# A change to a kernel

A Trainium2 kernel in raw Bass. Each change is traced through the code before it is run; then its result is given, and at the end why.

## The inputs

From the reference program:

~~~python
D_MODEL = 1024
BATCH = 1
SEQ = 512
DEPTH = 1
RET_HEADS = 4
RET_DV = D_MODEL // RET_HEADS
RET_DK = RET_DV // 2
RET_QK = RET_HEADS * RET_DK
RET_V = RET_HEADS * RET_DV
RET_CHUNK = 128
ROPE_BASE = 10000.0
CONV_WIDTH = D_MODEL
CONV_KERNEL = 31
PEER_HEADS = 8
PEER_DKEY = 256
PEER_NKEYS = 128
PEER_EXPERTS = PEER_NKEYS * PEER_NKEYS
PEER_TOPK = 16
PEER_BLOCK = 128
EPS = 1e-6
N_ADA = 6
kernel_name = "hybrid_retention_conformer_peer_block"
_drawn_inputs = setup_inputs
def setup_inputs(seed: int = 0) -> dict:
    key = jax.random.key(seed)
    ks = jax.random.split(key, 24)
    f32 = jnp.float32
    L = DEPTH
    n_in = 2 * RET_QK + 2 * RET_V + 2 * CONV_WIDTH + 2 * D_MODEL
    def nrm(k, shape, scale):
        return jax.random.normal(k, shape, f32) * scale
    def gain(k, shape):
        return 1.0 + 0.02 * jax.random.normal(k, shape, f32)
    x = jax.random.normal(ks[0], (BATCH, SEQ, D_MODEL), f32)
    c = jax.random.normal(ks[1], (BATCH, D_MODEL), f32)
    offsets = jax.random.randint(ks[2], (BATCH, 1), 0, 4096, dtype=jnp.int32)
    positions = (offsets + jnp.arange(SEQ, dtype=jnp.int32)[None, :]).astype(jnp.int32)
    return {
        "x": x,
        "c": c,
        "positions": positions,
        "w_ada": nrm(ks[3], (L, D_MODEL, N_ADA * D_MODEL), 0.5 * D_MODEL ** -0.5),
        "b_ada": nrm(ks[4], (L, N_ADA * D_MODEL), 0.01),
        "norm_mix_gain": gain(ks[5], (L, D_MODEL)),
        "w_in": nrm(ks[6], (L, D_MODEL, n_in), D_MODEL ** -0.5),
        "ret_gn_gain": gain(ks[7], (L, RET_V)),
        "w_dw": nrm(ks[8], (L, CONV_KERNEL, 1, CONV_WIDTH), CONV_KERNEL ** -0.5),
        "b_dw": nrm(ks[9], (L, CONV_WIDTH), 0.01),
        "conv_ln_gain": gain(ks[10], (L, CONV_WIDTH)),
        "conv_ln_bias": nrm(ks[11], (L, CONV_WIDTH), 0.01),
        "w_pw2": nrm(ks[12], (L, CONV_WIDTH, D_MODEL), CONV_WIDTH ** -0.5),
        "w_out": nrm(ks[13], (L, D_MODEL, D_MODEL), D_MODEL ** -0.5),
        "norm_ffn_gain": gain(ks[14], (L, D_MODEL)),
        "w_peer_q": nrm(ks[15], (L, D_MODEL, PEER_HEADS * PEER_DKEY), D_MODEL ** -0.5),
        "peer_subkeys1": nrm(ks[16], (L, PEER_NKEYS, PEER_DKEY // 2), (PEER_DKEY // 2) ** -0.5),
        "peer_subkeys2": nrm(ks[17], (L, PEER_NKEYS, PEER_DKEY // 2), (PEER_DKEY // 2) ** -0.5),
        "peer_u": nrm(ks[18], (L, PEER_EXPERTS, D_MODEL), D_MODEL ** -0.5),
        "peer_v": nrm(ks[19], (L, PEER_EXPERTS, D_MODEL), PEER_TOPK ** -0.5),
        "final_norm_gain": gain(ks[20], (D_MODEL,)),
    }
def setup_inputs(seed=0):
    import zlib
    import numpy as np
    out = dict(_drawn_inputs(seed))
    spreads = {}
    factors = {'b_ada': 6.718,
     'norm_mix_gain': 8.0,
     'ret_gn_gain': 22.319,
     'b_dw': 64.0,
     'conv_ln_gain': 64.0,
     'conv_ln_bias': 200.0,
     'norm_ffn_gain': 63.156,
     'final_norm_gain': 27.342}
    for name, (base, spread) in spreads.items():
        noise = np.random.default_rng([zlib.crc32(name.encode()), seed]).standard_normal(out[name].shape)
        drawn = base * np.exp(spread * noise) if base else spread * noise
        out[name] = __import__('jax').numpy.asarray(drawn.astype(out[name].dtype))
    for name, factor in factors.items():
        out[name] = (out[name] * factor).astype(out[name].dtype)
    return out
~~~

## The kernel

This version passes the check below. Parts that the changes do not touch are left out, as marked.

~~~python
from contextlib import ExitStack
import numpy as np
import concourse.bass as bass
from concourse import mybir
ALU = mybir.AluOpType
ACT = mybir.ActivationFunctionType
F32 = mybir.dt.float32
F32R = mybir.dt.float32r
U32 = mybir.dt.uint32
I32 = mybir.dt.int32
AX_X = mybir.AxisListType.X
P = 128
KB = 1024
EPS = 1e-6
ROPE_BASE = 10000.0
RET_HEADS = 4
PEER_HEADS = 8
TOPK = 16
# ... lines 19 to 38 left out
class Steps:
    def __init__(self, eng, sem):
        self.eng, self.sem, self.n, self.var, self.per = eng, sem, 0, None, 0
    def inc(self, instruction):
        instruction.then_inc(self.sem, 1)
        self.n += 1
# ... lines 45 to 54 left out
    def loop(self, var, per):
        self.var, self.per, self.start = var, per, self.n
    def end(self, rounds):
        assert self.n == self.start + self.per, (self.n - self.start, self.per)
        self.n, self.var = self.start + self.per * rounds, None
def block_program(nc, x, c, positions, w_ada, b_ada, norm_mix_gain, w_in, ret_gn_gain, w_dw, b_dw,
                  conv_ln_gain, conv_ln_bias, w_pw2, w_out, norm_ffn_gain, w_peer_q, peer_subkeys1,
                  peer_subkeys2, peer_u, peer_uT, peer_v, final_norm_gain, tables, out):
    T, D = x.shape[1], x.shape[2]
    NB = T // P
    KD = D // P
    HU = KD // 2
    NC = 512
    TAPS = w_dw.shape[1]
    PAD = TAPS - 1
    TAPS_FIRST = 10
    NKEYS, DHALF = peer_subkeys1.shape[1], peer_subkeys1.shape[2]
    DKEY = 2 * DHALF
    DV = D // RET_HEADS
    QKV = 2 * RET_HEADS * P
    TILES = peer_uT.shape[0]
    ND = NB - 1
    TD = ND * P
    GT = 8
    GROUPS = TD // GT
    GB = P // GT
    TB = 20
    PIECES = 8
    RAW = 4
    W_TILE = 64
    NPAIR = PEER_HEADS * TOPK
    NG = 3
# ... lines 87 to 89 left out
    HEAD_TILES = W_TILE // PEER_HEADS
    U_USES = (G_BODY // 2 + 1, G_BODY // 2)
    assert NB == 4 and KD == 8 and DHALF == P and NKEYS == P and DV == 2 * P and PEER_HEADS * TOPK == P and TILES == NKEYS
    with ExitStack() as ctx:
        def sem(name):
            return ctx.enter_context(nc.semaphore(name))
        def at(name, shape, offset, dt=F32):
            return nc.alloc_sbuf_tensor_at(name, shape, dt, offset=16 * KB + 512 + offset)[:]
        R = [i * 16 * KB for i in range(7)] + [113 * KB, 129 * KB]
# ... lines 99 to 106 stand in the diff
        x1 = at("x1", [P, NB, D], R[2])
        ada_w = at("ada_w", [P, 2, 2 * D], R[3])
        val = at("val", [P, NB, D], R[3])
# ... lines 110 to 120 left out
        conv = at("conv", [P, KD, T], R[7])
# ... lines 122 to 129 left out
        tile_raw = [at(f"tile_raw{n}", [P, KD, P], R[3] + 4 * n * KB) for n in range(2)]
        tile_raw += [at(f"tile_raw{n}", [P, KD, T], R[n - 2])[:, :, TD:T] for n in range(2, RAW)]
        def by_k(tile):
            return tile.rearrange("p (k e) -> p k e", k=KD)
        tile_hi = at("tile_hi", [P, 2, D], W + 32 * KB, F32R)
        gathered = [at(f"gathered{n}", [P, D], o) for n, o in enumerate(
            (W + 28 * KB, W + 40 * KB, W + 44 * KB, R[3] + 8 * KB, W + 52 * KB, W + 48 * KB))]
        scores = at("scores", [P, 2 * PEER_HEADS, T], R[4])
        stage = at("stage", [P, NKEYS, P], R[4])
        acts_in, routes_in = (at(n, [P, RAW, TD], R[4] + 6 * i * KB) for i, n in enumerate(("acts_in", "routes_in")))
        weighted = at("weighted", [P, 2, TD], R[4] + 12 * KB)
        wt_hi, wt_lo = (at(n, [P, 2, TD], R[4] + (16 + 4 * i) * KB, F32R) for i, n in enumerate(("wt_hi", "wt_lo")))
        out_buf = at("out_buf", [P, NB, D], R[4] + 24 * KB)
# ... lines 143 to 146 left out
        dots = at("dots", [P, NPAIR], R[8] + 11 * KB)
        dots_now = at("dots_now", [P, NG], R[8] + 11 * KB + 512)
        queryT = at("queryT", [P, 4, T], R[6] + 16 * KB)
# ... lines 150 to 156 stand in the diff
        def placer(start, end):
            state = [start]
            def place(name, shape, dt=F32):
# ... lines 160 to 166 left out
        squares = at("squares", [P, 2, T], W + 48 * KB)
        NT = 2 * RET_HEADS * P + P + P // 2 + P
        tab = place("tab", [P, NT])
        ones = place("ones", [P, P])
        colsT = place("colsT", [P, KD, TAPS + 3])
# ... lines 172 to 183 left out
        vals = place("vals", [P, 2, NB, TOPK])
        idx_u = place("idx_u", [P, 2, NB, TOPK], U32)
        idx_f = place("idx_f", [P, 2, NB, TOPK])
# ... lines 187 to 198 left out
        acts_dram = nc.dram_tensor("acts_dram", [TILES, P, TD], F32, kind="Internal").ap()
        routes_dram = nc.dram_tensor("routes_dram", [TILES, P, TD], F32, kind="Internal").ap()
        ps = ctx.enter_context(nc.psum_tensor("ps", [P, 8, NC], F32))
        tab_in, c_in, x_loaded, b_ada_in, pos_in = (sem(n) for n in ("tab_in", "c_in", "x_loaded", "b_ada_in", "pos_in"))
        cols_in, sub_in, row_in, x_again = (sem(n) for n in ("cols_in", "sub_in", "row_in", "x_again"))
        ada_in = [sem("ada_in0"), sem("ada_in1")]
        w_loaded = [sem("w_loaded0"), sem("w_loaded1")]
        tile_loaded = [sem(f"tile_loaded{i}") for i in range(RAW)]
        weighted_in = [sem(f"weighted_in{i}") for i in range(RAW)]
        zeroed, silu_c, ada_used = sem("zeroed"), sem("silu_c"), sem("ada_used")
        w_high, w_low, half_done = sem("w_high"), sem("w_low"), sem("half_done")
        bank_ready = sem("bank_ready")
        bank_free = [sem(f"bank_free{i}") for i in range(4)]
        job_ready = sem("job_ready")
        job_free = [sem(f"job_free{i}") for i in range(4)]
        dve_steps, conv_steps = sem("dve_steps"), sem("conv_steps")
        sumsq, var_ready, std_ready = sem("sumsq"), sem("var_ready"), sem("std_ready")
        tokens_ready, high_ready = sem("tokens_ready"), sem("high_ready")
        gate_written, gain_applied, row_used = sem("gate_written"), sem("gain_applied"), sem("row_used")
        glu_zero, angles, sines, rotated = sem("glu_zero"), sem("angles"), sem("sines"), sem("rotated")
# ... lines 219 to 225 stand in the diff
        stage_written = sem("stage_written")
        tile_high, tile_low, tile_used = sem("tile_high"), sem("tile_low"), sem("tile_used")
        acts_ready = sem("acts_ready")
        acts_written = [sem("acts_written0"), sem("acts_written1")]
        g_loaded = [sem(f"g_loaded{i}") for i in range(2 * NG)]
        g_free = [sem(f"g_free{i}") for i in range(2 * NG)]
        heads_found, index_copied, dots_done, dots_gelu = (
            sem(n) for n in ("heads_found", "index_copied", "dots_done", "dots_gelu"))
        wt_ready, wt_high, wt_low = sem("wt_ready"), sem("wt_high"), sem("wt_low")
# ... lines 235 to 244 stand in the diff
        def job_bank(*job):
            return ps[:, 4 + JOB[job] % 4, :]
        def job_may_start(pe, *job):
            if JOB[job] >= 4:
                pe.wait_ge(job_free[JOB[job] % 4], JOB[job] // 4)
        def job_is_ready(eng, *job):
            eng.wait_ge(job_ready, JOB[job] + 1)
        def job_freed(*job):
            return job_free[JOB[job] % 4]
        def job_is_read(eng, *job):
            eng.wait_ge(job_free[JOB[job] % 4], JOB[job] // 4 + 1)
        GLU_COL = QKV + 2 * D
        N_GLU, N_TOK = 2 * D // NC, (w_in.shape[2] - 2 * D) // NC
        N_LOW = GLU_COL // NC
        PW = 1 + N_GLU + N_TOK
# ... lines 260 to 272 left out
        def _(sp):
# ... lines 274 to 277 left out
            def ada_unit(a):
                part, j = divmod(a, KD)
                if a >= 2:
                    sp.wait_ge(ada_used, a - 1)
                sp.dma_start(ada_w[:, a % 2], w_ada_v[:, j, part * 2 * D:(part + 1) * 2 * D]).then_inc(ada_in[a % 2], 16)
            sp.dma_start(cond, c.rearrange("a (p j) -> p (a j)", j=KD)).then_inc(c_in, 16)
# ... lines 284 to 294 left out
            with sp.Fori(0, N_TOK - N_LOW) as ch:
                for half in range(2):
                    weight_unit(w_in_v, ch * NC + (GLU_COL + 2 * D), ch * 2 + (2 * (N_GLU + N_LOW) + half), half)
            for n, view in enumerate((w_pw_v, w_out_v)):
                for ch in range(D // NC):
# ... lines 300 to 306 stand in the diff
                    weight_unit(w_q_v, ch * NC, ch * 2 + (2 * (WQ - 1) + half), half)
            def load_tile(table, tile, raw, n, first=False):
                if not first:
                    sp.wait_ge(tile_low, n - (RAW - 1))
                sp.dma_start(tile_raw[raw], table[tile]).then_inc(tile_loaded[raw], 16)
            def write_acts(n, slot):
                sp.wait_ge(acts_ready, n + 1)
                sp.dma_start(acts_dram[n], acts[:, slot]).then_inc(acts_written[slot], 16)
# ... lines 315 to 317 left out
            sp.wait_ge(scores_ready, 4 * (N_WQ - 1) + 1)
            for raw in range(2, RAW):
                load_tile(peer_uT, raw, raw, raw, first=True)
            with sp.Fori(0, TILES // RAW - 1) as four:
                for j in range(RAW):
# ... lines 323 to 346 stand in the diff
                sp.wait_ge(out_ready, b + 1)
                sp.dma_start(out_v[:, b], out_buf[:, b]).then_inc(out_written, 16)
            sp.wait_ge(out_written, 16 * NB)
        @block.gpsimd
        def _(pool):
# ... lines 352 to 354 left out
            pool.memset(ones, 1.0).then_inc(zeroed, 1)
            pool.memset(glu[:, :, 0:PAD], 0.0).then_inc(glu_zero, 1)
            def low_part(u, half):
                pool.wait_ge(w_high, u + 1)
                pool.tensor_tensor(w_lo[:, half], w_raw[:, half], w_hi[:, half].bitcast(F32),
                                   ALU.subtract).then_inc(w_low, 1)
# ... lines 361 to 365 left out
            for ch in range(GATE_R, WQ):
# ... lines 367 to 374 left out
                if ch == GATE_C:
                    pool.wait_ge(row_in, 32)
                    for b in range(NB):
                        bank_is_read(pool, GATE_C - 1, b)
                        pool.tensor_tensor(ret_gate[:, b], ret_gate[:, b], row, ALU.mult).then_inc(gain_applied, 1)
# ... lines 380 to 382 left out
            def tile_low_part(n, raw):
                pool.wait_ge(tile_high, n + 1)
                pool.tensor_tensor(by_k(tile_lo[:, raw % 2]), tile_raw[raw], by_k(tile_hi[:, raw % 2].bitcast(F32)),
                                   ALU.subtract).then_inc(tile_low, 1)
# ... lines 387 to 391 left out
                                        ).then_inc(g_loaded[slot], 16)
            def u_round(r, buf, use, tile, raw, slots=NG, first=False):
                for slot in range(slots if not first else 0):
                    wait_apart(pool, g_loaded[buf * NG + slot], use * 16, glu_zero)
                pool.tensor_copy(expert_u[:, buf, 0:slots], experts[:, bass.ds(r * NG, slots)]).then_inc(index_copied, 1)
                tile_low_part(tile, raw)
                wait_apart(pool, index_copied, r + 1, glu_zero)
                for slot in range(slots):
                    if slot == 1:
                        tile_low_part(tile + 1, raw + 1)
                    gather(peer_u[0], buf * NG + slot, expert_u[:, buf, slot:slot + 1], None if first else use)
            def head_tiles(h, first=False):
                rounds_at = 0 if first else HEAD_TILES - 4
                for j in range(0, HEAD_TILES, 2):
                    tile = h * HEAD_TILES + j
                    if j == rounds_at:
                        wait_apart(pool, heads_found, h + 1, glu_zero)
                    if 0 <= j - rounds_at < 4:
                        buf = (j - rounds_at) // 2
# ... lines 411 to 438 left out
        def _(act):
# ... lines 440 to 467 left out
            def square_root(n, dst, src):
                act.wait_ge(var_ready, n)
                act.activation(dst, src, ACT.Sqrt).then_inc(std_ready, 1)
# ... lines 471 to 491 left out
            for ch in range(1, PW):
                weight_high(ch + 1, 0)
                k = ch - 1 - N_GLU
                for i in range(4):
# ... lines 496 to 513 left out
                    if ch == GATE_R and i == 0:
                        act.wait_ge(rotated, NB)
                    if branch and ch > GATE_R:
# ... lines 517 to 522 stand in the diff
                        act.activation(mod[:, i // 2, i % 2 * NC:i % 2 * NC + NC], job_bank("ada", i),
                                       ACT.Copy).then_inc(job_freed("ada", i), 1)
                    act.wait_ge(row_used, 1)
                    act.dma_start(row, ret_gn_gain[0].partition_broadcast(P)).then_inc(row_in, 16)
# ... lines 527 to 532 stand in the diff
                act.activation((kT if half else qT)[:, :, b * P:(b + 1) * P],
# ... lines 534 to 558 stand in the diff
            act.wait_ge(gain_applied, NB)
            job_is_ready(act, "var", 0)
            act.dma_start(row, norm_ffn_gain[0].partition_broadcast(P)).then_inc(row_in, 16)
# ... lines 562 to 568 left out
            for b in range(NB):
                act.wait_ge(x1_ready, (D // NC - 1) * NB + b + 1)
                act.activation(retn[:, b], x1[:, b], ACT.Square, accum_out=n_s[:, b:b + 1]).then_inc(sumsq, 1)
# ... lines 572 to 598 left out
            def tile_split(n, raw, use):
# ... lines 600 to 602 left out
                act.activation(by_k(tile_hi[:, raw % 2]), tile_raw[raw], ACT.Copy).then_inc(tile_high, 1)
            def expert_gelu(n, slot, first=False):
                act.wait_ge(tile_used, n + 1)
                if not first:
                    act.wait_ge(acts_written[slot], (n - slot) * 8)
# ... lines 608 to 610 left out
            def tile_step(four, j, first=False):
                split_ahead(four, j)
                expert_gelu(four * RAW + j, j % 2, first)
# ... lines 614 to 618 left out
                ins.then_inc(routes_staged, 1)
            for n in range(2):
                tile_split(n, n, 0)
            score_copy(N_WQ - 1)
            for j in range(RAW):
                tile_step(0, j, first=j < 2)
            with act.Fori(1, W_TILE // RAW) as four:
                for j in range(RAW):
                    tile_step(four, j)
            act.wait_ge(exp_in, 1)
            weights = pairs[:, WT].rearrange("p b n -> p (b n)")
            act.activation(weights, weights, ACT.Exp).then_inc(exp_ready, 1)
            def routes_block(b, first=False):
                with act.Fori(0, GB // RAW) as i:
                    for j in range(RAW):
                        tile_step(i + b * (TB // RAW) + W_TILE // RAW, j)
                        if j == 0 and not first:
                            act.wait_ge(stage_written, b * (16 * PIECES))
# ... lines 637 to 652 left out
            def weighted_split(m, slot):
                act.wait_ge(wt_ready, m + 1)
                act.activation(wt_hi[:, slot], weighted[:, slot], ACT.Copy).then_inc(wt_high, 1)
# ... lines 656 to 659 left out
            with act.Fori(0, TILES // RAW - 1) as four:
                for j in range(RAW):
                    split_ahead(four + TILES // RAW, j)
                    weighted_split(four * RAW + (j + 2), j % 2)
# ... lines 664 to 671 stand in the diff
        def _(pe):
            def product3(dst, stat_, moving, start, stop):
                (sh, sl), (mh, ml) = stat_, moving
# ... lines 675 to 679 left out
            def chunk(ch, tokens_stationary):
                for half in range(2):
                    pe.wait_ge(w_low, ch * 2 + (half - 1))
                    for i in range(4):
                        if half == 0:
                            pe.wait_ge(bank_free[i], ch)
                        for k in range(HU):
                            tok = (slice(None), HU * half + k, slice(i * P, (i + 1) * P) if tokens_stationary else slice(None))
                            w = (slice(None), half, k, slice(None) if tokens_stationary else slice(i * P, (i + 1) * P))
                            tok, w = both(hT_hi, hT_lo, *tok), both(w_hi, w_lo, *w)
                            a, b = (tok, w) if tokens_stationary else (w, tok)
                            mm = product3(ps[:, i], a, b, half == 0 and k == 0, half == 1 and k == HU - 1)
                        if half == 1:
                            mm.then_inc(bank_ready, 1)
                    if half == 0:
                        mm.then_inc(half_done, 1)
            def transposes(job, sources):
                job_may_start(pe, *job)
                for n, src in enumerate(sources):
                    mm = pe.transpose(job_bank(*job)[:, n * P:(n + 1) * P], src, ident)
# ... lines 700 to 713 left out
            for i in range(4):
                pe.matmul(ps[:, i], ones, ada_acc1[:, i * NC:(i + 1) * NC], start=True, stop=True).then_inc(bank_ready, 1)
# ... lines 716 to 720 left out
            pe.wait_ge(ada_used, 3 * KD)
            for i in range(2 * NB):
# ... lines 723 to 749 stand in the diff
                              start=True, stop=True).then_inc(job_ready, 1)
                for g in range(NB // 2):
# ... lines 752 to 755 left out
                    for bb in range(2):
                        b = 2 * g + bb
                        for j in range(b + 1):
                            mm = pe.matmul(job_bank("ret", h, g)[:, bb * DV:(bb + 1) * DV],
                                           ret_scores[:, j, b * P:(b + 1) * P], val[:, j, h * DV:(h + 1) * DV],
                                           start=j == 0, stop=j == b)
                    mm.then_inc(job_ready, 1)
            pe.wait_ge(y_low, KD)
# ... lines 764 to 773 left out
            def head_scores(c, first=False):
                for i in range(4):
# ... lines 776 to 778 left out
                    for b in range(NB):
                        mm = pe.matmul(ps[:, 4 + i, b * NKEYS:(b + 1) * NKEYS], queryT[:, i, b * P:(b + 1) * P],
# ... lines 781 to 789 left out
            def expert_tile(n, slot, first=False):
# ... lines 791 to 795 left out
                for k in range(KD):
                    mm = product3(ps[:, 4 + slot, 0:TD], both(tile_hi, tile_lo, slice(None), slot, slice(k * P, (k + 1) * P)),
                                  both(hT_hi, hT_lo, slice(None), k, slice(0, TD)), k == 0, k == KD - 1)
                mm.then_inc(tile_used, 1)
            def routes_group(g, slot, first=False):
# ... lines 801 to 803 left out
                for t in range(GT):
                    mm = pe.matmul(ps[:, 2 * slot + t * 2 // GT, t % (GT // 2) * P:(t % (GT // 2) + 1) * P],
# ... lines 806 to 813 left out
            for i in range(3):
                for b in range(ND):
                    mm = pe.transpose(ps[:, i, b * P:(b + 1) * P], pairs[:, i, b], ident)
# ... lines 817 to 835 left out
            def value_tile(m, slot, first=False, last=False):
                pe.wait_ge(wt_low, m + 1)
                pe.wait_ge(tile_low, m + (TILES + 1))
                for b in range(ND):
                    for half in range(D // NC):
                        mm = product3(ps[:, b * D // NC + half],
# ... lines 842 to 855 left out
        def _(dve):
            st = Steps(dve, dve_steps)
            def root_reciprocal(n, v, s, y, t):
                dve.wait_ge(std_ready, n)
                st.do(dve.reciprocal(y, s))
                st.do(dve.tensor_tensor(t, v, y, ALU.mult))
                st.do(dve.tensor_tensor(t, t, y, ALU.mult))
                st.do(dve.tensor_scalar(t, t, -0.5, 1.5, ALU.mult, ALU.add))
                st.do(dve.tensor_tensor(y, y, t, ALU.mult))
# ... lines 865 to 936 left out
            for b in range(NB):
# ... lines 938 to 949 left out
                dve.tensor_tensor(second, second, t1, ALU.add).then_inc(rotated, 1)
                dve.wait_ge(rotated, b + 1)
            conv_taps(TAPS_FIRST, TAPS)
            dve.wait_ge(conv_steps, KD * TAPS)
            job_is_ready(dve, "mean", 0)
            for t in range(KD):
                ins = dve.scalar_tensor_tensor(out=conv[:, t], in0=job_bank("mean", 0), scalar=-1.0 / D, in1=conv[:, t],
                                               op0=ALU.mult, op1=ALU.add)
# ... lines 958 to 973 stand in the diff
                        job_is_read(dve, "ret", h - 1, 0)
                        job_is_read(dve, "ret", h - 1, 1)
                    bank = job_bank("scores", h, j)
                    for i in range(j, NB):
# ... lines 978 to 980 left out
                        else:
                            ins = dve.scalar_tensor_tensor(out=ret_scores[:, j, blk], in0=bank[:, blk],
# ... lines 983 to 988 stand in the diff
                st.inc(dve.bn_stats(stat[:, n], retn[:, b, h * DV:(h + 1) * DV]))
            st.wait()
            for n in range(NS):
                st.inc(dve.bn_aggr(mv[:, n], stat[:, n]))
# ... lines 993 to 1001 stand in the diff
                part = retn[:, b, h * DV:(h + 1) * DV]
                st.inc(dve.tensor_scalar(part, part, mv[:, n, 0:1], n_y[:, n:n + 1], ALU.subtract, ALU.mult))
            st.wait()
            dve.wait_ge(gain_applied, NB)
# ... lines 1006 to 1010 left out
            dve.scalar_tensor_tensor(out=mod[:, SCALE2], in0=mod[:, SCALE2], scalar=1.0, in1=row,
                                     op0=ALU.add, op1=ALU.mult).then_inc(row_used, 1)
# ... lines 1013 to 1032 left out
            for b in range(NB):
                st.do(dve.scalar_tensor_tensor(out=h2[:, b], in0=x1[:, b], scalar=n_y[:, b:b + 1], in1=mod[:, SCALE2],
                                               op0=ALU.mult, op1=ALU.mult))
                dve.tensor_tensor(h2[:, b], h2[:, b], mod[:, SHIFT2], ALU.add).then_inc(tokens_ready, 1)
            dve.wait_ge(tokens_ready, 2 * NB)
            transposed_low("h2T", hT_hi, hT_lo, 4 * NB)
            grid = [P, NB, TOPK, TOPK]
            def each(op):
                for half in range(2):
                    for b in range(NB):
                        op(half, b)
            def topk(h):
                wait_apart(dve, scores_copied, h * 2 + 2, sumsq)
# ... lines 1046 to 1049 left out
                each(lambda a, b: st.inc(dve.max_index(idx_u[:, a, b, 0:8], vals[:, a, b, 0:8], work[:, a, b])))
                each(lambda a, b: st.inc(dve.match_replace(work[:, a, b], vals[:, a, b, 0:8], work[:, a, b], VERY_LOW)))
                st.wait_apart()
                each(lambda a, b: st.inc(dve.max(vals[:, a, b, 8:16], work[:, a, b])))
                st.wait_apart()
                each(lambda a, b: st.inc(dve.max_index(idx_u[:, a, b, 8:16], vals[:, a, b, 8:16], work[:, a, b])))
                for b in range(NB):
                    st.inc(dve.tensor_tensor(cand[:, b].rearrange("p (i j) -> p i j", i=TOPK),
                                             vals[:, 0, b].unsqueeze(2).broadcast_to([P, TOPK, TOPK]),
                                             vals[:, 1, b].unsqueeze(1).broadcast_to([P, TOPK, TOPK]), ALU.add))
                st.wait_apart()
                for b in range(NB):
                    st.inc(dve.max(top[:, b, 0:8], cand[:, b]))
                st.wait_apart()
                for b in range(NB):
                    st.inc(dve.max_index(pos_u[:, b, 0:8], top[:, b, 0:8], cand[:, b]))
# ... lines 1066 to 1080 left out
                flat = [P, NB * TOPK, TOPK]
                for a in range(2):
                    st.inc(dve.tensor_tensor(onehot[:, a], iota[:, 0:TOPK].unsqueeze(1).broadcast_to(flat),
                                             pick_f[:, a].rearrange("p b k -> p (b k)").unsqueeze(2).broadcast_to(flat),
                                             ALU.is_equal))
                st.wait()
                each(lambda a, b: st.inc(dve.tensor_tensor(
                    onehot[:, a, b * TOPK:(b + 1) * TOPK], onehot[:, a, b * TOPK:(b + 1) * TOPK],
                    idx_f[:, a, b].unsqueeze(1).broadcast_to([P, TOPK, TOPK]), ALU.mult)))
                st.wait_apart()
                for a, key in ((0, K1), (1, K2)):
                    st.inc(dve.tensor_reduce(pairs[:, key, :, bass.ds(h * TOPK, TOPK)],
                                             onehot[:, a].rearrange("p (b k) i -> p b k i", b=NB), AX_X, ALU.add))
                st.wait()
                k1, k2 = (pairs[:, key, ND, bass.ds(h * TOPK, TOPK)] for key in (K1, K2))
                dve.scalar_tensor_tensor(out=experts[:, bass.ds(h * TOPK, TOPK)], in0=k1, scalar=float(NKEYS), in1=k2,
                                         op0=ALU.mult, op1=ALU.add).then_inc(heads_found, 1)
            def row_dots(r, buf, use, slots=NG):
                for slot in range(slots):
                    n = buf * NG + slot
                    dve.wait_ge(g_loaded[n], use * 16 + 16)
                    dve.tensor_tensor_reduce(gathered[n], gathered[n], h2[:, ND], 1.0, 0.0, ALU.mult, ALU.add,
                                             dots_now[:, slot:slot + 1]).then_inc(g_free[n], 1)
                for slot in range(slots):
                    wait_apart(dve, g_free[buf * NG + slot], use + 1, sumsq)
                st.do(dve.tensor_copy(dots[:, bass.ds(r * NG, slots)], dots_now[:, 0:slots]))
            TOPK_STEPS = 1 + 4 * 8 + 8 + NB + 5 * NB + 2 + 3 + 2 + 8 + 2
            topk(0)
            with dve.Fori(1, PEER_HEADS) as h:
                st.loop(h - 1, TOPK_STEPS + 2)
                topk(h)
                for buf in range(2):
                    row_dots(h * 2 + (buf - 2), buf, h - 1)
            st.end(PEER_HEADS - 1)
            st.wait()
            dve.engine_nop().then_inc(exp_in, 1)
            dve.wait_ge(exp_ready, 1)
            by_head = pairs[:, WT].rearrange("p b (h k) -> p (b h) k", k=TOPK)
            st.do(dve.tensor_reduce(pair_sum, by_head, AX_X, ALU.add))
            st.do(dve.reciprocal(pair_sum, pair_sum))
# ... lines 1121 to 1147 left out
            PAIRS_B = GB // 2
            for b in range(ND):
# ... lines 1150 to 1166 left out
                else:
                    first, end = (base + PAIRS_B) // 2, (base + TB // 2) // 2
# ... lines 1169 to 1192 left out
            def add_row(four, j):
                buf, n = j // 2, j // 2 * NG + j % 2
                dve.wait_ge(g_loaded[n], four * 16 + (U_USES[buf] + 1) * 16)
                last = (j - 1) % RAW
                dve.wait_ge(g_free[last // 2 * NG + last % 2], four + (U_USES[last // 2] + (j > 0)))
                dve.scalar_tensor_tensor(out=yacc, in0=gathered[n], scalar=coef[:, bass.ds(four * RAW + j, 1)],
                                         in1=yacc, op0=ALU.mult, op1=ALU.add).then_inc(g_free[n], 1)
# ... lines 1200 to 1212 left out
            for j in range(RAW):
                weighted_tile(TILES // RAW - 1, j)
# ... lines 1215 to 1230 stand in the diff
            for b in range(NB):
                dve.scalar_tensor_tensor(out=out_buf[:, b], in0=x1[:, b], scalar=n_y[:, b:b + 1], in1=row,
# ... lines 1233 to 1250 left out
~~~

## The check

Each version is built for the chip and then run in the instruction-level simulator with its race detector on. The run must end, and the outputs must be finite and agree with the reference within bounds. A version can fail by a data race, a semaphore race, a deadlock, NaN or inf, wrong values, a read of memory that it has not written, or a refusal by the build. The simulator fills memory that was never written with NaN and refuses most reads of bytes that still belong to an earlier tile.

## Change 1, to the kernel above

~~~diff
--- before.py
+++ after.py
@@ -99,8 +99,8 @@
         W = 145 * KB
         hT_hi, hT_lo = at("hT_hi", [P, KD, T], R[0], F32R), at("hT_lo", [P, KD, T], R[1], F32R)
         sub_raw = at("sub_raw", [P, 2, P], R[1])
-        ret_scores = at("ret_scores", [P, NB, T], R[0])
-        cv_v, cv_s, cv_y, cv_t = (at(f"cv_{n}", [P, T], R[0] + (8 + 2 * i) * KB) for i, n in enumerate("vsyt"))
+        ret_scores = at("ret_scores", [P, NB, T], R[2])
+        cv_v, cv_s, cv_y, cv_t = (at(f"cv_{n}", [P, T], R[2] + (8 + 2 * i) * KB) for i, n in enumerate("vsyt"))
         qT, kT = at("qT", [P, RET_HEADS, T], R[1]), at("kT", [P, RET_HEADS, T], R[1] + 8 * KB)
         ada_acc2 = at("ada_acc2", [P, 4 * D], R[2])
         qk = at("qk", [P, NB, QKV], R[2])
@@ -150,7 +150,7 @@
         hot = at("hot", [P, 2, GT, 2, P], W)
         tile_lo = at("tile_lo", [P, 2, D], W + 16 * KB, F32R)
         acts = at("acts", [P, 2, TD], W + 24 * KB)
-        squares_out = at("squares_out", [P, NB, D], R[0])
+        squares_out = at("squares_out", [P, NB, D], R[4] + 44 * KB)
         work = at("work", [P, 2, NB, NKEYS], R[6])
         cand = at("cand", [P, NB, TOPK * TOPK], R[6] + 4 * KB)
         onehot = at("onehot", [P, 2, NB * TOPK, TOPK], R[6] + 8 * KB)
@@ -219,7 +219,7 @@
         conv_done, centered, squared, y_ready, y_silu, y_high, y_low = (
             sem(n) for n in ("conv_done", "centered", "squared", "y_ready", "y_silu", "y_high", "y_low"))
         merged, x1_ready = sem("merged"), sem("x1_ready")
-        query_ready, scores_ready, scores_copied = sem("query_ready"), sem("scores_ready"), sem("scores_copied")
+        scores_ready, scores_copied = sem("scores_ready"), sem("scores_copied")
         pairs_found, exp_in, exp_ready, pairs_ready, pairs_turned = (
             sem(n) for n in ("pairs_found", "exp_in", "exp_ready", "pairs_ready", "pairs_turned"))
         hot_ready, routes_ready, routes_staged = sem("hot_ready"), sem("routes_ready"), sem("routes_staged")
@@ -235,10 +235,8 @@
         out_ready, out_written = sem("out_ready"), sem("out_written")
         jobs = [("cols", 0), ("cols", 1), ("sub", 0)]
         jobs += [("hT", i) for i in range(2 * NB)] + [("ada", i) for i in range(2 * NB)]
-        jobs += [("rot", i) for i in range(2 * NB)] + [("mean", 0)]
-        VAR_HEAD = RET_HEADS // 2
+        jobs += [("mean", 0), ("var", 0)] + [("rot", i) for i in range(2 * NB)]
         for h in range(RET_HEADS):
-            jobs += [("var", 0)] * (h == VAR_HEAD)
             jobs += [("scores", h, j) for j in range(NB)] + [("ret", h, g) for g in range(NB // 2)]
         jobs += [("mT", i) for i in range(2 * NB)] + [("h2T", i) for i in range(2 * NB)]
         JOB = {name: n for n, name in enumerate(jobs)}
@@ -300,7 +298,8 @@
                     for half in range(2):
                         weight_unit(view, ch * NC, 2 * (N_GLU + N_TOK + 2 * n + ch) + half, half)
                 if n == 0:
-                    job_is_ready(sp, "rot", 2 * NB - 1)
+                    job_is_ready(sp, "ret", RET_HEADS - 1, 1)
+                    sp.wait_ge(y_ready, KD)
                     sp.dma_start(x1, x[0].rearrange("(b p) d -> p b d", p=P)).then_inc(x_again, 16)
             with sp.Fori(0, N_WQ) as ch:
                 for half in range(2):
@@ -323,24 +322,26 @@
                     load_tile(peer_uT, four * RAW + (RAW + j), j, four * RAW + (RAW + j))
                     write_acts(four * RAW + j, j % 2)
             v_view = peer_v[0].rearrange("(t p) (k e) -> t p k e", p=P, k=KD)
-            def load_weighted(m, slot, first=False):
+            def load_weighted(four, j, first=False):
+                m = four * RAW + j
                 if not first:
                     sp.wait_ge(wt_ready, m - (RAW - 1))
-                sp.dma_start(acts_in[:, slot], acts_dram[m]).then_inc(weighted_in[slot], 16)
-                sp.dma_start(routes_in[:, slot], routes_dram[m]).then_inc(weighted_in[slot], 16)
+                sp.dma_start(acts_in[:, j], acts_dram[m]).then_inc(weighted_in[j], 16)
+                sp.dma_start(routes_in[:, j], routes_dram[m]).then_inc(weighted_in[j], 16)
             for j in range(RAW):
                 load_tile(v_view, j, j, TILES + j)
                 write_acts(TILES - RAW + j, j % 2)
             sp.wait_ge(stage_written, 16 * PIECES * ND)
-            for s in range(2):
-                sp.wait_ge(acts_written[s], 16 * TILES // 2)
-            for slot in range(RAW):
-                load_weighted(slot, slot, first=True)
+            for j in range(RAW):
+                sp.wait_ge(acts_written[j % 2], (j // 2 + 1) * 16)
+                load_weighted(0, j, first=True)
+            for slot in range(2):
+                sp.wait_ge(acts_written[slot], 16 * TILES // 2)
             sp.wait_ge(dots_done, 1)
             sp.dma_start(row, final_norm_gain.partition_broadcast(P)).then_inc(row_in, 16)
             with sp.Fori(1, TILES // RAW) as four:
                 for j in range(RAW):
-                    load_weighted(four * RAW + j, j)
+                    load_weighted(four, j)
                     load_tile(v_view, four * RAW + j, j, four * RAW + (TILES + j))
             out_v = out[0].rearrange("(b p) d -> p b d", p=P)
             for b in range(NB):
@@ -517,6 +518,13 @@
                         bank_is_read(act, ch - 1, i)
                     act.activation(dst, ps[:, i], func).then_inc(gate_written if branch else bank_free[i], 1)
                 weight_high(ch + 1, 1)
+                if ch == PW - 2:
+                    act.wait_ge(gain_applied, NB)
+                    for t in range(KD):
+                        act.wait_ge(centered, t + 1)
+                        if t >= 2:
+                            act.wait_ge(conv_done, t - 1)
+                        act.activation(squares[:, t % 2], conv[:, t], ACT.Square).then_inc(squared, 1)
                 if ch == N_GLU:
                     for i in range(2 * NB):
                         job_is_ready(act, "ada", i)
@@ -527,6 +535,7 @@
                     act.wait_ge(angles, 2)
                     act.activation(sin_, ang, ACT.Sin).then_inc(sines, 1)
                     act.activation(cos_, rest, ACT.Sin).then_inc(sines, 1)
+            square_root(2, cv_s, cv_v)
             for n in range(2 * NB):
                 b, half = divmod(n, 2)
                 job_is_ready(act, "rot", n)
@@ -534,25 +543,17 @@
                                job_bank("rot", n).rearrange("p (a b) -> p a b", a=RET_HEADS),
                                ACT.Copy).then_inc(job_freed("rot", n), 1)
             for h in range(RET_HEADS):
-                if h == VAR_HEAD:
-                    act.wait_ge(gain_applied, NB)
-                    for t in range(KD):
-                        act.wait_ge(centered, t + 1)
-                        if t >= 2:
-                            act.wait_ge(conv_done, t - 1)
-                        act.activation(squares[:, t % 2], conv[:, t], ACT.Square).then_inc(squared, 1)
-                    square_root(2, cv_s, cv_v)
                 for g in range(NB // 2):
                     job_is_ready(act, "ret", h, g)
                     act.activation(retn[:, 2 * g:2 * g + 2, h * DV:(h + 1) * DV],
                                    job_bank("ret", h, g).rearrange("p (a b) -> p a b", a=2),
                                    ACT.Copy).then_inc(job_freed("ret", h, g), 1)
-            for t in range(KD):
-                act.wait_ge(y_ready, t + 1)
-                act.activation(conv[:, t], conv[:, t], ACT.Silu, bias=colsT[:, t, TAPS + 2:TAPS + 3],
-                               scale=colsT[:, t, TAPS + 1:TAPS + 2]).then_inc(y_silu, 1)
-                act.wait_ge(y_silu, t + 1)
-                act.activation(hT_hi[:, t], conv[:, t], ACT.Copy).then_inc(y_high, 1)
+                for t in range(h * KD // RET_HEADS, (h + 1) * KD // RET_HEADS):
+                    act.wait_ge(y_ready, t + 1)
+                    act.activation(conv[:, t], conv[:, t], ACT.Silu, bias=colsT[:, t, TAPS + 2:TAPS + 3],
+                                   scale=colsT[:, t, TAPS + 1:TAPS + 2]).then_inc(y_silu, 1)
+                    act.wait_ge(y_silu, t + 1)
+                    act.activation(hT_hi[:, t], conv[:, t], ACT.Copy).then_inc(y_high, 1)
             square_root(3, n_s, n_v)
             weight_high(PW + 1, 0)
             weight_high(PW + 1, 1)
@@ -664,8 +665,8 @@
             for j in range(RAW - 2):
                 split_ahead(2 * TILES // RAW - 1, j)
                 weighted_split(TILES - RAW + j + 2, j % 2)
-            for b in range(NB):
-                act.wait_ge(x1_ready, D // NC * NB + b + 1)
+            for n, b in enumerate([ND] + list(range(ND))):
+                act.wait_ge(x1_ready, D // NC * NB + n + 1)
                 act.activation(squares_out[:, b], x1[:, b], ACT.Square, accum_out=n_s[:, b:b + 1]).then_inc(sumsq, 1)
             square_root(5, n_s[:, 0:NB], n_v[:, 0:NB])
         @block.tensor
@@ -723,27 +724,27 @@
                 job_may_start(pe, "ada", i)
                 pe.matmul(job_bank("ada", i), ones, ada_acc2[:, i * NC:(i + 1) * NC],
                           start=True, stop=True).then_inc(job_ready, 1)
-            with pe.Fori(1 + N_GLU, PW) as ch:
+            with pe.Fori(1 + N_GLU, PW - 1) as ch:
                 chunk(ch, True)
+            job_may_start(pe, "mean", 0)
+            pe.wait_ge(conv_steps, KD * TAPS)
+            for t in range(KD):
+                mm = pe.matmul(job_bank("mean", 0), ones, conv[:, t], start=t == 0, stop=t == KD - 1)
+            mm.then_inc(job_ready, 1)
+            chunk(PW - 1, True)
+            job_may_start(pe, "var", 0)
+            for t in range(KD):
+                pe.wait_ge(squared, t + 1)
+                mm = pe.matmul(job_bank("var", 0), ones, squares[:, t % 2], start=t == 0, stop=t == KD - 1)
+                mm.then_inc(conv_done if t < KD - 1 else job_ready, 1)
             for n in range(2 * NB):
                 b, half = divmod(n, 2)
                 pe.wait_ge(rotated, b + 1)
                 transposes(("rot", n), [qk[:, b, (RET_HEADS * half + h) * P:(RET_HEADS * half + h + 1) * P]
                                         for h in range(RET_HEADS)])
-            job_may_start(pe, "mean", 0)
-            pe.wait_ge(conv_steps, KD * TAPS)
-            for t in range(KD):
-                mm = pe.matmul(job_bank("mean", 0), ones, conv[:, t], start=t == 0, stop=t == KD - 1)
-            mm.then_inc(job_ready, 1)
             for n in range(2 * NB):
                 job_is_read(pe, "rot", n)
             for h in range(RET_HEADS):
-                if h == VAR_HEAD:
-                    job_may_start(pe, "var", 0)
-                    for t in range(KD):
-                        pe.wait_ge(squared, t + 1)
-                        mm = pe.matmul(job_bank("var", 0), ones, squares[:, t % 2], start=t == 0, stop=t == KD - 1)
-                        mm.then_inc(conv_done if t < KD - 1 else job_ready, 1)
                 for j in range(NB):
                     job_may_start(pe, "scores", h, j)
                     pe.matmul(job_bank("scores", h, j)[:, j * P:T], kT[:, h, j * P:(j + 1) * P], qT[:, h, j * P:T],
@@ -958,16 +959,15 @@
                 ins.then_inc(centered if t < KD - 1 else job_freed("mean", 0), 1)
             job_is_read(dve, "mean", 0)
             dve.engine_nop().then_inc(centered, 1)
+            job_is_ready(dve, "var", 0)
+            dve.tensor_scalar(cv_v, job_bank("var", 0), 1.0 / D, EPS, ALU.mult, ALU.add).then_inc(job_freed("var", 0), 1)
+            job_is_read(dve, "var", 0)
+            dve.engine_nop().then_inc(var_ready, 1)
+            root_reciprocal(2, cv_v, cv_s, cv_y, cv_t)
+            for t in range(KD):
+                dve.tensor_tensor(conv[:, t], conv[:, t], cv_y, ALU.mult).then_inc(y_ready, 1)
             for h in range(RET_HEADS):
                 gamma = 1.0 - 2.0 ** (-5.0 - h)
-                if h == VAR_HEAD:
-                    job_is_ready(dve, "var", 0)
-                    dve.tensor_scalar(cv_v, job_bank("var", 0), 1.0 / D, EPS, ALU.mult, ALU.add).then_inc(job_freed("var", 0), 1)
-                    job_is_read(dve, "var", 0)
-                    dve.engine_nop().then_inc(var_ready, 1)
-                    root_reciprocal(2, cv_v, cv_s, cv_y, cv_t)
-                    for t in range(KD):
-                        dve.tensor_tensor(conv[:, t], conv[:, t], cv_y, ALU.mult).then_inc(y_ready, 1)
                 for j in range(NB):
                     job_is_ready(dve, "scores", h, j)
                     if h and j == 0:
@@ -983,6 +983,9 @@
                                                            scalar=float(gamma ** (P * (i - j))), in1=decay[:, h],
                                                            op0=ALU.mult, op1=ALU.mult)
                     ins.then_inc(job_freed("scores", h, j), 1)
+            for t in range(KD):
+                dve.wait_ge(y_high, t + 1)
+                dve.tensor_tensor(hT_lo[:, t], conv[:, t], hT_hi[:, t].bitcast(F32), ALU.subtract).then_inc(y_low, 1)
             for n in range(NS):
                 b, h = divmod(n, RET_HEADS)
                 job_is_read(dve, "ret", h, b // 2)
@@ -993,9 +996,6 @@
             st.wait()
             dve.tensor_scalar(n_v, mv[:, :, 1], EPS, None, ALU.add).then_inc(var_ready, 1)
             dve.wait_ge(var_ready, 3)
-            for t in range(KD):
-                dve.wait_ge(y_high, t + 1)
-                dve.tensor_tensor(hT_lo[:, t], conv[:, t], hT_hi[:, t].bitcast(F32), ALU.subtract).then_inc(y_low, 1)
             root_reciprocal(3, n_v, n_s, n_y, n_t)
             for n in range(NS):
                 b, h = divmod(n, RET_HEADS)
@@ -1215,16 +1215,15 @@
             for j in range(1, RAW):
                 add_row(TILES // RAW - 1, j)
             dve.wait_ge(g_free[NG + 1], U_USES[1] + TILES // RAW)
-            dve.wait_ge(tile_used, 2 * TILES)
-            for b in range(NB):
+            for n, b in enumerate([ND] + list(range(ND))):
+                if n == 1:
+                    dve.wait_ge(tile_used, 2 * TILES)
                 for half in range(D // NC):
                     cols_h = slice(half * NC, (half + 1) * NC)
                     total = ps[:, b * D // NC + half] if b < ND else yacc[:, cols_h]
                     st.inc(dve.tensor_tensor(out_buf[:, b, cols_h], total, mod[:, GATE2, cols_h], ALU.mult))
-                if b:
-                    dve.tensor_tensor(x1[:, b - 1], x1[:, b - 1], out_buf[:, b - 1], ALU.add).then_inc(x1_ready, 1)
                 st.wait()
-            dve.tensor_tensor(x1[:, ND], x1[:, ND], out_buf[:, ND], ALU.add).then_inc(x1_ready, 1)
+                dve.tensor_tensor(x1[:, b], x1[:, b], out_buf[:, b], ALU.add).then_inc(x1_ready, 1)
             token_variance(3)
             root_reciprocal(5, n_v[:, 0:NB], n_s[:, 0:NB], n_y[:, 0:NB], n_t[:, 0:NB])
             dve.wait_ge(row_in, 64)
~~~

### Trace

1. The hunks in order.
 - Hunk 1: `ret_scores` and `cv_v, cv_s, cv_y, cv_t` move from `R[0]` to `R[2]`.
 - Hunk 2: `squares_out` moves from `R[0]` to `R[4] + 44 * KB`.
 - Hunk 3: semaphore `query_ready` is dropped.
 - Hunk 4: job order becomes mean, var, rot, then scores/ret; PSUM banks 4 to 7 are renumbered and `VAR_HEAD` goes.
 - Hunk 5: the reload of `x1` waits for the last `ret` job and `y_ready`, not the last `rot` job.
 - Hunk 6: `load_weighted` takes `four, j`; the `acts_written` waits are split.
 - Hunks 7 to 9: on ScalarE the squares move to `ch == PW - 2`, `square_root(2, ...)` goes before the rot copies, and the Silu work is spread over the heads.
 - Hunk 10: the final squares run over blocks 3, 0, 1, 2.
 - Hunk 11: on TensorE, mean goes before `chunk(PW - 1)`, var after it, rot after var.
 - Hunk 12: on VectorE, var and `y_ready` go before the heads.
 - Hunks 13 and 14: `hT_lo` is written before the group statistics.
 - Hunk 15: the last sum starts with block `ND`.

2. Bytes of hunk 1. `qk = at("qk", [P, NB, QKV], R[2])` has QKV = 2·4·128 = 1024, so block b covers R[2] + 4b KB to R[2] + 4(b+1) KB, 16 KB in all. `ret_scores` is 4·512·4 = 8 KB, over blocks 0 and 1. `cv_v` is 8 to 10 KB, the q half of block 2; `cv_s` is 10 to 12 KB, its k half; `cv_y` is 12 to 14 KB, the q half of block 3; `cv_t` is 14 to 16 KB, its k half. Question: is `qk` finished with when the `cv_*` bytes are first written?

3. The last reader of `qk` is TensorE: `transposes(("rot", n), [qk[:, b, (RET_HEADS * half + h) * P: ...` with `b, half = divmod(n, 2)`. n = 4 reads exactly the bytes of `cv_v`, n = 5 those of `cv_s`, n = 6 those of `cv_y`, n = 7 those of `cv_t`. In the new program these stand after the var matmuls.

4. The writers. VectorE: `job_is_ready(dve, "var", 0)`, then `dve.tensor_scalar(cv_v, job_bank("var", 0), ...)`, then `root_reciprocal(2, cv_v, cv_s, cv_y, cv_t)`, which waits `std_ready` for 2 and runs `reciprocal(y, s)` and the products into `t` and `y`. ScalarE: `square_root(2, cv_s, cv_v)`, now before the rot copies. None of these waits for a `rot` job. The condition "var ready" comes when TensorE ends var, before its first rot transpose.

5. Could bank hand-offs order them? Job numbers: cols and sub 0 to 2, hT 3 to 10, ada 11 to 18, mean 19, var 20, rot 21 to 28. `job_may_start` for rot 3 (job 24, bank slot 0) waits `job_free[0]` for 6, whose sixth increment is var's, attached to the write of `cv_v`. So rot 4 (job 25), later on TensorE's in-order stream, reads `qk[:, 2]` after `cv_v` has replaced its q half. That pair is ordered, in the wrong direction: the transpose takes variances for q.

6. Rot 5 (job 26, slot 2) waits `job_free[2]` for 6, given by the copy of rot 1 (job 22). That copy is behind the Sqrt on ScalarE, which the Trainium skill's ScalarE queue text calls strict FIFO. So its read of `cv_s`'s bytes also comes behind the Sqrt: values again wrong.

7. Rot 6 (job 27, slot 3) waits `job_free[3]` for 6, given by the copy of rot 2 (job 23), again ScalarE. It then reads R[2] + 12 to 14 KB. VectorE's `reciprocal` into `cv_y` waits only `std_ready`, which the Sqrt increments. Both instructions hang from ScalarE, and nothing leads from the transpose to the reciprocal or from the reciprocal to the transpose. The same holds for rot 7 (job 28, slot 0, waiting for 7 from job 24's copy) against the two products into `cv_t`, and for the last product into `cv_y`. The Trainium skill's architecture page says the engines are independent and synchronise only through semaphores, and calls unsynced access to the same memory a hazard. This is a read and a write of the same SBUF bytes with no order.

8. Does a later wait hide it? `job_is_read(pe, "rot", n)` is on TensorE only. VectorE's next wait on TensorE's work is `job_is_ready(dve, "scores", 0, 0)`, after `root_reciprocal` and all eight `y_ready` products. It comes too late for `cv_y` and `cv_t`. `rotated` is VectorE's own increment, made before, and covers only write then read. The race stands.

9. `ret_scores` in R[2]: the first write waits for a scores job, which TensorE issues after `job_is_read` of all rot jobs. That half is safe. Hunk 5: `x1` lands in R[2] after `ret` of head 3 and `y_ready` 8, so after the last reads of `ret_scores` and `cv_y`. It closes.

10. Deadlock by hunks 7 and 11? ScalarE at `ch == PW - 2` has first called `weight_high(PW - 1, 1)`, and TensorE's mean waits for `conv_steps`, then `chunk(PW - 1)` needs `w_low` and banks freed by ch = PW - 2. Squares t = 0, 1 go ahead, t = 2 waits `conv_done` 1 from TensorE's var after that chunk. No cycle shows. The VectorE lines before the tap loop and the pool's `GATE_C` lines are partly left out.

11. Hunks 8 and 9: `hT_hi[:, t]` is written after `y_ready`, which follows var, which follows TensorE's last chunk; the readers are done. `hT_lo`, in R[1] with `qT, kT`, is written after VectorE has met every scores job, the last reads of those. Closed.

12. Hunk 2: R[4] + 44 KB is 108 to 124 KB, over the end of `stage` and part of `conv`. ScalarE writes it after all value tiles, while `out_buf` ends at R[4] + 40 KB. No printed live reader remains.

13. Hunk 6: slot j's first load waits `acts_written[j % 2]` at 16 or 32. Because DMAs finish out of order, the count 32 could only come from both writes here if no third one is in flight, but all earlier tiles have been issued, up to 64 each. So a count of 16 does not by itself name tile 0; the ScalarE wait `act.wait_ge(acts_written[slot], (n - slot) * 8)` makes each write land before its slot is refilled, and these have long been met. It closes.

14. Hunks 10 and 15: VectorE adds blocks 3, 0, 1, 2 and ScalarE follows the same order with n + 1. It closes. Hunk 3's name has no printed use.

15. Weighing. Two faults come from one overlap: q and k of block 2 are overwritten before their transposes, certain wrong values seen only at the outputs; and `cv_y`, `cv_t` written against transposes 6 and 7 with no order, on every schedule. The race detector meets the second during the run, far before the outputs are compared. The forecast is a data race on `qk` block 3.

Verdict before the run: it fails with a data race (chance of passing: 3 in 100).

### Result

The version failed with a data race.

~~~text
RaceCondition: Single-core race (core 0)
READ(qk_60) without proper synchronization with prior op WRITE(cv_y_55) which is DVE instruction #347, but this READ is only synchronized with DVE instructions through #346.
Prior Instruction I-4882 : DVE Reciprocal wait:S[std_ready]>=2 out=[dt.float32@cv_y_55_set:[[512, 128], [1, 512]]] in=[dt.float32@cv_s_54_set:[[512, 128], [1, 512]]]  update:S[dve_steps]++1
Current Instruction I-2629 :  PE Matmult wait:S[job_free3]>=6 out=[dt.float32@ps_set+3584:[[4096, 128], [1, 128]]] in=[dt.float32@tab_120_set+1024:[[1344, 128], [1, 128]], dt.float32@qk_60_set+3072:[[4096, 128], [1, 128]]] start_tensor_calc=True stop_tensor_calc=True is_transpose=True tile_size=(128, 128) tile_position=(0, 0) 
~~~

## Trying a fix

Step 7 found it: `Reciprocal` #347 writes `cv_y_55` unordered against transpose 6, reading `qk_60` at +3072 (`job_free3` >= 6). The `cv_*` tiles need bytes dead after var; the patch takes `R[0]`, with `cv_y` last, under `hT_hi[:, 7]`, which waits for `y_ready` 8.

~~~diff
--- before.py
+++ after.py
@@ -101,5 +101,5 @@
         sub_raw = at("sub_raw", [P, 2, P], R[1])
         ret_scores = at("ret_scores", [P, NB, T], R[2])
-        cv_v, cv_s, cv_y, cv_t = (at(f"cv_{n}", [P, T], R[2] + (8 + 2 * i) * KB) for i, n in enumerate("vsyt"))
+        cv_v, cv_s, cv_t, cv_y = (at(f"cv_{n}", [P, T], R[0] + (8 + 2 * i) * KB) for i, n in enumerate("vsty"))
         qT, kT = at("qT", [P, RET_HEADS, T], R[1]), at("kT", [P, RET_HEADS, T], R[1] + 8 * KB)
         ada_acc2 = at("ada_acc2", [P, 4 * D], R[2])
~~~

`cv_*` leave `qk` alone; var follows `chunk(PW - 1)`, so the old `hT_hi` reads are over. ScalarE writes `hT_hi[:, 4]` to `hT_hi[:, 6]` after the last uses of `cv_v`, `cv_s`, `cv_t`; `hT_hi[:, 7]` waits `y_ready` 8, which covers every read of `cv_y`. `ret_scores` stays in `R[2]`. The risk is a second fault in the other moves, such as `squares_out` or the `acts_written` waits, where left-out lines matter. Chance of passing: 80 in 100.

The patched version passed the check.

The pass confirms that the race is gone and that the check finds no other fault behind it; the patched version was not run on a chip. The patch cures the fault with no added wait and keeps the `y_ready` waits per tile. It gives up the `cv_` part of hunk 1. `sp.wait_ge(y_ready, KD)` before the `x1` load now guards no byte of R[2] and could go.

## Why change 1 failed

The deciding rule comes from the Trainium skill's architecture page: engines are ordered only by semaphores.

Before the change two things protected these lines. R[0] kept the `cv_` tiles off `qk`, and var came after the rot jobs and two heads.

A chip would be harmed: `cv_v` and `cv_s` overwrite block 2 before rot 4 and 5 read it, by the code's own semaphores and, for `cv_s`, ScalarE's in-order queue (not run).

The trace in hindsight. The forecast was right, and step 7 decided it.

One detail is incomplete and two are false. Incomplete is step 7, "the two products into `cv_t`": `root_reciprocal` writes `t` three times, two products and a `tensor_scalar`. Step 12, "over the end of `stage`": `stage` spans 64 to 128 KB, so 108 to 124 KB lies inside it and spares the last 4 KB. Step 12, "ScalarE writes it after all value tiles": the semaphores give that for blocks 0 to 2 only, since `x1_ready` for block `ND` is given before `dve.wait_ge(tile_used, 2 * TILES)`. None of these touches the finding.

Step 10 rested partly on left-out lines. The patched version keeps that order of jobs and waits and ran to its end, so the deadlock doubt is closed for this check.

The other fault named, block 2 overwritten before rot 4 and 5, is absent from the patched version, where the `cv_` buffers are in R[0].

To carry over. When a change moves a buffer or reorders jobs, list the last reader of the old contents of its bytes in the new program order and, where it and the first write are compute instructions, find a path from it to the first write, made of semaphore waits or explicit drains, where the order within an engine's queue carries it only from a compute instruction to the increment of a later one, and from a wait or drain to what stands behind it. A shared ancestor on a third engine is not such a path.
